# A change to a kernel

A Trainium2 kernel in Tile. Each change is traced through the code before it is run; then its result is given, and at the end why.

## The inputs

From the reference program:

~~~python
D_MODEL = 1024
BATCH = 1
SEQ = 1024
DEPTH = 2
CTX_LEN = 256
GRID_W = 64
Q_BLOCK = 128
ROPE_THETA = 10000.0
NORM_EPS = 1e-6
N_MIXERS = 2
GQA_HEADS = 16
GQA_KV_HEADS = 4
GQA_GROUP = GQA_HEADS // GQA_KV_HEADS
GQA_HEAD_DIM = 64
GQA_WIDTH = GQA_HEADS * GQA_HEAD_DIM
GQA_KV_WIDTH = GQA_KV_HEADS * GQA_HEAD_DIM
GQA_IN_COLS = 2 * GQA_KV_WIDTH + 2 * GQA_WIDTH
GQA_CTX_COLS = 2 * GQA_KV_WIDTH
MLA_HEADS = 16
MLA_NOPE = 64
MLA_ROPE = 32
MLA_V = 64
MLA_Q_LORA = 384
MLA_KV_LORA = 256
MLA_WIDTH = MLA_HEADS * MLA_V
MLA_CTX_COLS = MLA_KV_LORA + MLA_ROPE
MLA_IN_COLS = MLA_CTX_COLS + MLA_Q_LORA + MLA_WIDTH
kernel_name = "hybrid_gqa_mla_diffusion_block"
_drawn_inputs = setup_inputs
def setup_inputs(seed: int = 0) -> dict:
    key = jax.random.key(seed)
    ks = jax.random.split(key, 24)
    D = D_MODEL
    return {
        "x": _normal(ks[0], (BATCH, SEQ, D), 1.0),
        "c": _normal(ks[1], (BATCH, D), 1.0),
        "ctx": _normal(ks[2], (BATCH, CTX_LEN, D), 1.0),
        "c_ctx": _normal(ks[3], (D,), 1.0),
        "l0_w_mod": _normal(ks[4], (D, 3 * D), 0.5 * D ** -0.5),
        "l0_b_mod": _normal(ks[5], (3 * D,), 0.01),
        "l0_norm": _gain(ks[6], D),
        "l0_w_in": _normal(ks[7], (D, GQA_IN_COLS), D ** -0.5),
        "l0_q_norm": _gain(ks[8], GQA_HEAD_DIM),
        "l0_k_norm": _gain(ks[9], GQA_HEAD_DIM),
        "l0_w_out": _normal(ks[10], (GQA_WIDTH, D), GQA_WIDTH ** -0.5),
        "l1_w_mod": _normal(ks[11], (D, 3 * D), 0.5 * D ** -0.5),
        "l1_b_mod": _normal(ks[12], (3 * D,), 0.01),
        "l1_norm": _gain(ks[13], D),
        "l1_w_in": _normal(ks[14], (D, MLA_IN_COLS), D ** -0.5),
        "l1_kv_a_norm": _gain(ks[15], MLA_KV_LORA),
        "l1_w_kv_b": _normal(ks[16], (MLA_KV_LORA, MLA_HEADS * (MLA_NOPE + MLA_V)), MLA_KV_LORA ** -0.5),
        "l1_q_a_norm": _gain(ks[17], MLA_Q_LORA),
        "l1_w_q_b": _normal(ks[18], (MLA_Q_LORA, MLA_HEADS * (MLA_NOPE + MLA_ROPE)), MLA_Q_LORA ** -0.5),
        "l1_q_norm": _gain(ks[19], MLA_NOPE + MLA_ROPE),
        "l1_k_nope_norm": _gain(ks[20], MLA_NOPE),
        "l1_k_rope_norm": _gain(ks[21], MLA_ROPE),
        "l1_w_out": _normal(ks[22], (MLA_WIDTH, D), MLA_WIDTH ** -0.5),
    }
def setup_inputs(seed=0):
    import zlib
    import numpy as np
    out = dict(_drawn_inputs(seed))
    spreads = {}
    factors = {'ctx': 8.0,
     'c_ctx': 3.369,
     'l0_b_mod': 8.0,
     'l0_norm': 8.0,
     'l0_q_norm': 8.0,
     'l0_k_norm': 8.0,
     'l1_b_mod': 8.0,
     'l1_norm': 8.0,
     'l1_kv_a_norm': 8.0,
     'l1_q_a_norm': 8.0,
     'l1_w_q_b': 4.025,
     'l1_q_norm': 8.0,
     'l1_k_nope_norm': 8.0,
     'l1_k_rope_norm': 21.726}
    for name, (base, spread) in spreads.items():
        noise = np.random.default_rng([zlib.crc32(name.encode()), seed]).standard_normal(out[name].shape)
        drawn = base * np.exp(spread * noise) if base else spread * noise
        out[name] = __import__('jax').numpy.asarray(drawn.astype(out[name].dtype))
    for name, factor in factors.items():
        out[name] = (out[name] * factor).astype(out[name].dtype)
    return out
~~~

## The kernel

This version passes the check below. Parts that the changes do not touch are left out, as marked.

~~~python
from contextlib import ExitStack
import numpy as np
import concourse.bass as bass
import concourse.tile as tile
from concourse import mybir
from concourse.masks import make_identity
from concourse._compat import with_exitstack
F32 = mybir.dt.float32
F32R = mybir.dt.float32r
BF16 = mybir.dt.bfloat16
AF = mybir.ActivationFunctionType
ALU = mybir.AluOpType
# ... lines 13 to 21 left out
TL = NL // P
TT = NT // P
EPS = 1e-6
def raw(ap):
    return ap.bitcast(F32)
@with_exitstack
def hybrid_kernel(ctx: ExitStack, tc: tile.TileContext, ins: dict, out: bass.AP):
# ... lines 29 to 35 left out
    rawp = ctx.enter_context(tc.tile_pool(name="raw", bufs=3))
# ... lines 37 to 53 left out
    q1l = dram.tile([16, 96, NL], F32, name="q1l")
    k1h = dram.tile([8, P, NT], F32, name="k1h")
    k1l = dram.tile([8, P, NT], F32, name="k1l")
    qad = dram.tile([2, 3, P, NL], F32, name="qad")
    kr1h = dram.tile([32, NT], F32, name="kr1h")
    kr1l = dram.tile([32, NT], F32, name="kr1l")
    vd = [dram.tile([n, TT, P, 256], F32, name=f"vd{n}") for n in (1, 4)]
    sgd = [dram.tile([8, P, NT], F32, name="sgd0"), dram.tile([8, P, NL], F32, name="sgd1")]
    od = [dram.tile([8, P, NT], F32, name="od0"), dram.tile([8, P, NL], F32, name="od1")]
    def in_order(engine):
        return tc.manual_schedule(engines={engine})
    def split(hi, lo, src):
        act.copy(hi, src)
        dve.tensor_sub(lo, src, raw(hi))
    def mm3(ps, lh, ll, rh, rl, ks, first=True, last=True, between=None):
        ks = list(ks)
        for i, k in enumerate(ks):
            pe.matmul(ps, lhsT=lh(k), rhs=rh(k), start=first and i == 0, stop=False)
            pe.matmul(ps, lhsT=lh(k), rhs=rl(k), start=False, stop=False)
            pe.matmul(ps, lhsT=ll(k), rhs=rh(k), start=False, stop=last and i == len(ks) - 1)
            if between is not None:
                between(i)
    def staged(items, *stages):
        items = list(items)
        held = {}
        for t in range(len(items) + len(stages) - 1):
            for j, stage in enumerate(stages):
                i = t - j
                if 0 <= i < len(items):
                    held[i] = stage(items[i], held.get(i))
    def later(item, held):
        return held
    def rstd_of(small, ss, n, tag):
        w = ss.shape[-1]
        ms = small.tile([P, w], F32, name=tag + "_ms", tag=tag + "_ms")
        dve.tensor_scalar(ms, ss, 1.0 / n, EPS, op0=ALU.mult, op1=ALU.add)
        rs = small.tile([P, w], F32, name=tag + "_rs", tag=tag + "_rs")
        pool.tensor_tensor(rs, ms, mhalf[:, :w], op=ALU.pow)
        return rs
    def ring_pair(dtype=F32R):
        a = ring.tile([P, 4096], dtype, name="wa", tag="wa")
        b = ring.tile([P, 4096], dtype, name="wb", tag="wb")
        return a, b
    lo_turn = [0]
    def sub_any(lo, a, b, share):
        lo_turn[0] += 1
        eng = dve if share and lo_turn[0] % share == 0 else pool
        eng.tensor_sub(lo, a, b)
    def load_weight(w, kt, c0, cols, share=2, slot=None, todo=None):
        a, b = slot or ring_pair()
        wh = a[:, : kt * cols].rearrange("p (k n) -> p k n", n=cols)
        wl = b[:, : kt * cols].rearrange("p (k n) -> p k n", n=cols)
        src = w[:, c0:c0 + cols].rearrange("(k p) n -> p k n", p=P)
        wid = min(cols, 1024)
        step = max(1, 1024 // cols)
        for k in range(0, kt, step):
            for c in range(0, cols, wid):
                n = min(step, kt - k)
                def piece(k=k, n=n, c=c):
                    r = rawp.tile([P, 1024], F32, name="wraw", tag="wraw")
# ... lines 114 to 124 stand in the diff
    fold = const.tile([P, 2], F32, name="fold")
    colsT = const.tile([P, 2, 32], F32, name="colsT")
    A = [const.tile([P, KT, 2], F32, name=f"A{i}") for i in range(2)]
    Bv = [const.tile([P, KT, 2], F32, name=f"B{i}") for i in range(2)]
    def cond_setup(sb, ps):
        rows = sb.tile([P, 1024], F32, name="condrows", tag="xt")[:16, :P]
        sp.dma_start(rows[0:8, :], ins["c"][0].rearrange("(a p) -> a p", p=P))
        sp.dma_start(rows[8:16, :], ins["c_ctx"].rearrange("(a p) -> a p", p=P))
        dve.reduce_sum(fold, ident.rearrange("p (j i) -> p i j", j=4)[:, 0:2, :], axis=AX.X)
        t = ps.tile([P, 512], F32, name="tp", tag="tp")[:, :16]
        pe.transpose(t, rows, ident[:16, :16])
        th = const.tile([P, 16], F32, name="condth")
        act.activation(th, t, AF.Tanh, scale=0.5)
        u = const.tile([P, 16], F32, name="condu")
        dve.scalar_tensor_tensor(u, th, 1.0, t, op0=ALU.add, op1=ALU.mult)
        dve.tensor_scalar(s32[:, :, 0:2], u.rearrange("p (j k) -> p k j", k=KT), 0.5, None, op0=ALU.mult)
    def cols_setup(sb, ps):
        rows = sb.tile([P, 1024], F32, name="colrows", tag="xt")[:64, :P]
        for l in range(2):
            sp.dma_start(rows[32 * l:32 * l + 24, :], ins[f"l{l}_b_mod"].rearrange("(a p) -> a p", p=P))
            sp.dma_start(rows[32 * l + 24:32 * l + 32, :], ins[f"l{l}_norm"].rearrange("(a p) -> a p", p=P))
        t = ps.tile([P, 512], F32, name="tp", tag="tp")[:, :64]
        pe.transpose(t, rows, ident[:64, :64])
        dve.tensor_copy(colsT, t.rearrange("p (l j) -> p l j", l=2))
    def mod_sections(which, pool_of, bufs, rowp, ps_mod, ps_tp, lag):
        plan = {}
        at_step = 0
        for l, sec, half in which:
            st = {}
            w = ins[f"l{l}_w_mod"]
            cs = slice(half * 512, half * 512 + 512)
            for k in range(KT):
                def load(k=k, st=st, w=w, c0=sec * D + half * 512):
                    st[k] = pool_of.tile([P, 512], F32, name="mraw", tag="mraw", bufs=bufs)
                    sp.dma_start(st[k], w[k * P:(k + 1) * P, c0:c0 + 512])
                plan.setdefault(at_step, []).append(load)
                at_step += 1
                if k % 4 == 3:
                    def mult(ks=range(k - 3, k + 1), st=st):
                        if ks[0] == 0:
                            st["pm"] = ps_mod.tile([P, 512], F32, name="pm", tag="pm")
                        for q in ks:
                            c = 32 * (q % 4)
                            pe.matmul(st["pm"][c:c + 32, :], lhsT=s32[:, q, :], rhs=st.pop(q), start=q < 4, stop=q >= 4)
                    plan.setdefault(at_step - 1 + lag, []).append(mult)
            def rows(st=st, half=half):
                st["row"] = rowp.tile([P, 512], F32, name="modrow", tag="w512")
                (act.copy if half else dve.tensor_copy)(st["row"], st["pm"])
            def end(st=st, l=l, sec=sec, half=half, cs=cs):
                if sec == 2:
                    brow = rowp.tile([P, 512], F32, name="modbrow", tag="w512")[:2, :]
                    for r in range(2):
                        sp.dma_start(brow[r:r + 1, :],
                                     ins[f"l{l}_b_mod"][2 * D + cs.start:2 * D + cs.stop].rearrange("(o n) -> o n", o=1))
                    pg = ps_tp.tile([P, 512], F32, name="tp", tag="tp")[:2, :]
                    pe.matmul(pg, lhsT=fold, rhs=st["row"], start=True, stop=True)
                    dve.tensor_add(brow, pg, brow)
                    sp.dma_start(gated[l][:, cs], brow)
                    return
                t = ps_tp.tile([P, 512], F32, name="tp", tag="tp")
# ... lines 185 to 197 left out
            last = at_step - 1 + lag
            plan.setdefault(last, []).append(rows)
            plan.setdefault(last + min(lag, 2), []).append(end)
        for t in range(max(plan) + 1):
            for fn in plan.get(t, ()):
                fn()
            yield
    def drain(gen):
        for _ in gen:
            pass
    def norm_rows(xt, small):
        junk = small.tile([P, D], BF16, name="junk", tag="junk", bufs=1)
        ss = small.tile([P, 1], F32, name="xss", tag="xss")
        act.activation(junk, xt, AF.Square, accum_out=ss)
        rs = rstd_of(small, ss, D, "x")
        dve.tensor_scalar(xt, xt, rs, None, op0=ALU.mult)
    def modulate(l, pair, xs, hT, ps_tp, tmpp, share=2, k2s=range(KT // 2)):
        cond = 1 if pair == 4 else 0
        hh, hl = hT[cond]
        cs = slice(0, 256) if cond else slice(pair * 256, pair * 256 + 256)
        for k2 in k2s:
            t = ps_tp.tile([P, 512], F32, name="tp", tag="tp")
            for kk in range(2):
                for j in range(2):
                    k = 2 * k2 + kk
                    pe.transpose(t[:, kk * 256 + j * P: kk * 256 + (j + 1) * P], xs[j][:, k * P:(k + 1) * P], ident)
            h = tmpp.tile([P, 512], F32, name="hmod", tag="w512")
            for kk in range(2):
                k = 2 * k2 + kk
                dve.tensor_scalar(h[:, kk * 256:(kk + 1) * 256], t[:, kk * 256:(kk + 1) * 256],
                                  A[l][:, k, cond:cond + 1], Bv[l][:, k, cond:cond + 1], op0=ALU.mult, op1=ALU.add)
            hv = h.rearrange("p (k n) -> p k n", k=2)
            hi = hh[:, 2 * k2:2 * k2 + 2, cs]
            act.copy(hi, hv)
            sub_any(hl[:, 2 * k2:2 * k2 + 2, cs], hv, raw(hi), share)
    def h_cols(hT, tt):
        hh, hl = hT[0 if tt < TL else 1]
        cs = slice((tt % TL) * P, (tt % TL + 1) * P)
        return (lambda k: hh[:, k, cs]), (lambda k: hl[:, k, cs])
    def alloc_hT(st, name, n):
        tiles = st.enter_context(tc.tile_pool(name=name, bufs=1, reuse_waits="tile"))
        return tiles.tile([P, KT, n], F32R, name="hh"), tiles.tile([P, KT, n], F32R, name="hl")
    def gate_slice(l, c, m, s0, n, w, hT, ps_mm, wk):
        hh, hl = hT[0 if s0 < NL else 1]
        hs = slice(s0 % NL, s0 % NL + n)
        ms = slice(m * P, (m + 1) * P)
        ps = ps_mm.tile([P, 512], F32, name="mm", tag="mm")
        mm3(ps[:, :n], lambda k: w[0][:, k, ms], lambda k: w[1][:, k, ms],
            lambda k: hh[:, k, hs], lambda k: hl[:, k, hs], range(KT))
        th = wk.tile([P, 512], F32, name="gth", tag="w512")
        act.activation(th[:, :n], ps[:, :n], AF.Tanh, scale=0.5)
        dve.scalar_tensor_tensor(th[:, :n], th[:, :n], 1.0, ps[:, :n], op0=ALU.add, op1=ALU.mult)
        sp.dma_start(sgd[l][4 * c + m, :, s0:s0 + n], th[:, :n])
    class Attention:
        def __init__(self, l, units, ops):
            self.l, self.units, self.ops = l, units, ops
            self.state = {}
            self.vcache = {}
            self.kcache = {}
            self.sm = sm_pool
            self.step = 0
            self.deferred = []
            self.totals = []
            self.started = 0
            self.done = 0
            self.todo = []
            self.spare = None
            self.last_lat = [u for u in units if u["kind"] == "lat"][-1]
        def open_early(self, st):
            l = self.l
            pad(st.enter_context(tc.tile_pool(name=f"lead{l}", bufs=1, side="right", reuse_waits="tile")), 512)
            self.kp = st.enter_context(tc.tile_pool(name=f"kp{l}", bufs=self.ops["kbufs"], side="right", reuse_waits="tile"))
            self.qp = st.enter_context(tc.tile_pool(name=f"qp{l}", bufs=self.ops["qbufs"], side="right", reuse_waits="tile"))
            self.ps_m = st.enter_context(tc.tile_pool(name=f"psm{l}", bufs=2, space=PSUM, side="right", reuse_waits="tile"))
        def open_late(self, st, stp):
            l = self.l
            self.op = st.enter_context(tc.tile_pool(name=f"op{l}", bufs=3 - l, reuse_waits="tile"))
            if not l:
                self.qp2 = stp.enter_context(tc.tile_pool(name="qp0b", bufs=1, reuse_waits="tile"))
            self.vp = stp.enter_context(tc.tile_pool(name=f"vp{l}", bufs=1 + l, reuse_waits="tile"))
            self.pp = stp.enter_context(tc.tile_pool(name=f"pp{l}", bufs=3, reuse_waits="tile"))
            self.ap = stp.enter_context(tc.tile_pool(name=f"ap{l}", bufs=2, reuse_waits="tile"))
            self.rd = st.enter_context(tc.tile_pool(name=f"rd{l}", bufs=4, space=DRAM))
            self.ps_s = stp.enter_context(tc.tile_pool(name=f"pss{l}", bufs=2, space=PSUM, reuse_waits="tile"))
            self.ps_o = stp.enter_context(tc.tile_pool(name=f"pso{l}", bufs=2, space=PSUM, reuse_waits="tile"))
        def load_v(self, u):
            key, w = u["vg"], self.ops["vw"]
            if key not in self.vcache:
                v = self.vp.tile([P, TT, w], F32, name="v", tag="v")
                c0 = key[1]
                sp.dma_start(v, vd[self.l][key[0]].rearrange("t p n -> p t n")[:, :, c0:c0 + w])
                self.vcache[key] = v
            return self.vcache[key]
        def do_max(self, u, step):
            s = self.state[id(u)]
            kind, i, n = step
            m = self.ps_m.tile([P, 512], F32, name="mx", tag="mx")
            if kind == "lat":
                pe.matmul(m, lhsT=s["mq"][:, i * P:(i + 1) * P], rhs=s["mk"][:, n * 512:(n + 1) * 512], start=True, stop=True)
                dve.reduce_max(s["m"][:, i, n:n + 1], m, axis=AX.X)
            else:
                for a in range(2):
                    q = 2 * i + a
                    pe.matmul(m[:, a * 256:(a + 1) * 256], lhsT=s["mq"][:, q * P:(q + 1) * P],
                              rhs=s["mk"][:, NL:NT], start=True, stop=True)
                dve.reduce_max(s["m"][:, 2 * i:2 * i + 2, 2 if u["kind"] == "lat" else 0], m.rearrange("p (a b) -> p a b", a=2), axis=AX.X)
        def do_shift(self, u):
            s = self.state[id(u)]
            if u["kind"] == "lat":
                m = self.sm.tile([P, 8], F32, name="m1", tag="m1")
                dve.reduce_max(m, s["m"], axis=AX.X)
            else:
                m = s["m"][:, :, 0]
            def turn():
                t = self.spare
                if t is None:
                    t = self.ps_m.tile([P, 512], F32, name="mx", tag="mx")
                t = t[:8, 256:384]
                pe.transpose(t, m, ident)
# ... lines 317 to 323 stand in the diff
            lat = u["kind"] == "lat"
            s["m"] = self.sm.tile([P, 8, 3 if lat else 1], F32, name="m", tag="m" if lat else "mc")
            self.state[id(u)] = s
            if lat:
                self.todo += [(u, ("lat", i, n)) for i in range(8) for n in range(2)]
            self.todo += [(u, ("ctx", i, 0)) for i in range(4)]
            self.started += 1
        def maxima(self, upto, limit):
            while self.done < upto:
                if not self.todo and self.started < min(limit, len(self.units)):
                    self.start_unit()
                if not self.todo:
                    break
                u, m = self.todo.pop(0)
                self.done += 1
                self.do_max(u, m)
                if m[:2] == ("ctx", 3):
                    self.do_shift(u)
        def do_scores(self, u, kt, p, between):
            s = self.state[id(u)]
            ps = self.ps_s.tile([P, 1024], F32, name="st", tag="st")
            prods = self.ops["scores"](s, kt)
            for j, (lh, rf) in enumerate(prods):
                for n in range(2):
                    if (2 * j + n) % len(prods) == 0:
                        between()
                    pe.matmul(ps[:, n * 512:(n + 1) * 512], lhsT=lh, rhs=rf(n),
                              start=(j == 0), stop=(j == len(prods) - 1))
            act.activation(p, ps, AF.Exp, scale=self.ops["scale"])
        def pair_sum(self, p2):
            t = self.ap.tile([P, 1024], F32, name="acd", tag="acd")
            for n in range(2):
                ns = slice(n * 512, n * 512 + 512)
                dve.reduce_sum(t[:, ns], p2.rearrange("p a n -> p n a")[:, ns, :], axis=AX.X)
            return t
        def add_up(self, u, parts, last):
            s = self.state[id(u)]
            held = s.setdefault("parts", [])
            for b in parts:
                held.append(b)
                if len(held) == 1:
                    s["sum"] = b
                    continue
                a = s["sum"]
                t = self.ap.tile([P, 1024], F32, name="acp", tag="acp") if len(held) == 2 else a
                pool.tensor_add(t, a, b)
                s["sum"] = t
            s["total"] = ([s["sum"]] if held else []) + last
        def do_av(self, u, group, ps):
            s = self.state[id(u)]
            kts = u["kts"]
            if group[0] == kts[0]:
                s["av"] = self.ps_o.tile([P, 512], F32, name="av", tag="av")
                s["v"] = self.load_v(u)
            for kt, p in zip(group, ps):
                for n in range(2):
                    pe.matmul(s["av"][64 * n:64 * n + 64, :], lhsT=s["v"][:, kt, u["vc"]:u["vc"] + 64],
                              rhs=p[:, n * 512:(n + 1) * 512], start=kt == kts[0], stop=kt == kts[-1])
            if group[-1] == kts[-1]:
                self.finish(u)
                self.spare = s["av"]
        def later(self, *stages):
            for gap, fn in stages:
                self.deferred.append((self.step + gap, fn))
        def run_deferred(self, upto):
            due = sorted((d for d in self.deferred if d[0] <= upto), key=lambda d: d[0])
            self.deferred = [d for d in self.deferred if d[0] > upto]
            for d in due:
                d[1]()
        def finish(self, u):
            l, op, sm = self.l, self.op, self.sm
            s = self.state.pop(id(u))
            lat = u["kind"] == "lat"
            o = op.tile([P, 512], F32, name="os", tag="os")
            act.copy(o, s["av"])
            rb = op.tile([P, 512], F32, name="rb", tag="rb")
            sg = op.tile([P, 512], F32, name="sg", tag="sg")
            def parts(dst):
                if lat:
                    r = slice(64 * u["par"], 64 * u["par"] + 64)
                    return [(slice(64 * n, 64 * n + 64), dst[u["pair"], r, 512 * n:512 * n + 512], lambda t: t)
                            for n in range(2)]
                g = u["g"]
                return [(slice(0, P), dst[2 * g:2 * g + 2, :, NL:].rearrange("a p n -> p a n"),
                         lambda t: t.rearrange("p (a n) -> p a n", a=2))]
            for rows, src, view in parts(sgd[l]):
                sp.dma_start(view(sg[rows, :]), src)
            rrow = self.rd.tile([2, 512], F32, name="rrow", tag="rrow")
            cs = sm.tile([P, 8], F32, name="cs", tag="cs")
            def total_up():
                t = s["av"]
                for i, part in enumerate(s["total"]):
                    for q in range(4):
                        pe.matmul(t[32 * q:32 * q + 32, :256], lhsT=twos, rhs=part[:, q * 256:q * 256 + 256],
                                  start=i == 0, stop=i == len(s["total"]) - 1)
                act.copy(rb[:, :256], t[:, :256])
                for q in range(4):
                    sp.dma_start(cs[32 * q:32 * q + 32, :], rb[32 * q:32 * q + 1, :256])
            def invert():
                cr = sm.tile([P, 8], F32, name="cr", tag="cr")
                dve.reciprocal(cr, cs)
                sp.dma_start(rrow.rearrange("o (a b) -> (o a) b", b=8), cr)
            def spread():
                for n in range(2):
                    sp.dma_start(rb[64 * n:64 * n + 64, :], rrow[n:n + 1, :].broadcast_to([64, 512]))
            def scale():
                pool.tensor_mul(rb, rb, sg)
                pool.tensor_mul(o, o, rb)
            def store():
                for rows, dst, view in parts(od[l]):
                    sp.dma_start(dst, view(o[rows, :]))
            def total():
                total_up()
                self.later((3, invert), (5, spread), (8, scale), (10, store))
            self.totals.append(total)
        def run(self, lead, ahead, extra, tail, every):
            groups = []
            for t, u in enumerate(self.units):
# ... lines 442 to 448 stand in the diff
                        for v in self.units[t:t + 2]:
                            self.load_v(v)
                        while self.started < min(t + 1 + ahead, len(self.units)):
                            self.start_unit()
                    p2s = [self.pp.tile([P, 2, 1024], F32, name="p", tag="p") for _ in range(len(kts) // 2)]
                    ps = [p2[:, a, :] for p2 in p2s for a in range(2)]
                    if len(kts) % 2:
                        ps.append(self.pp.tile([P, 1024], F32, name="p1", tag="p1", bufs=2))
                    def one_more():
                        nonlocal count
                        count += 1
                        self.maxima(count, t + 1 + ahead)
                    for i, kt in enumerate(kts):
                        self.run_deferred(self.step)
                        self.do_scores(u, kt, ps[i], one_more)
                        self.step += 1
                    if final:
                        tail()
                    if final:
                        self.add_up(u, ps[:len(kts) // 3 * 2], ps[len(kts) // 3 * 2:])
                    elif len(kts) == 5:
                        self.add_up(u, ps[:2] + [ps[4], self.pair_sum(p2s[1])], [])
                    else:
# ... lines 472 to 480 stand in the diff
        def flush(self):
            self.run_deferred(1 << 30)
    def fetch_o(l, tt, r, ks):
        cs = slice(tt * P, (tt + 1) * P)
        sp.dma_start(r.rearrange("p (k n) -> p k n", n=P)[:, ks, :], od[l][ks, :, cs].rearrange("k p n -> p k n"))
    def fetch_first(l, n):
        rs = [rawp.tile([P, D], F32, name="oraw", tag="wraw") for _ in range(n)]
        for tt, r in enumerate(rs):
            fetch_o(l, tt, r, slice(0, KT - 1))
        return rs
    def out_proj(l, ws, resid, sink, nt, op, xp, gp, ps_y, first, started, by_half):
        gb = {}
        together = len(first)
        def load(tt):
            oh = op.tile([P, KT, P], F32R, name="oh", tag="oh")
            ol = op.tile([P, KT, P], F32R, name="ol", tag="ol")
            xt = xp.tile([P, D], F32, name="xt", tag="xt")
            ys = [ps_y.tile([P, 512], F32, name="y", tag="mm") for _ in range(2)]
            return oh, ol, xt, ys
        def load_x(tt, t):
            cond = 0 if tt < TL else 1
            if cond not in gb:
                gb[cond] = gp.tile([P, D], F32, name="gb", tag="gb")
                sp.dma_start(gb[cond], gated[l][cond:cond + 1, :].broadcast_to([P, D]))
            sp.dma_start(t[2], resid(tt))
        def split_o(t, r, ks):
            oh, ol = t[:2]
            rv = r.rearrange("p (k n) -> p k n", n=P)[:, ks, :]
            act.copy(oh[:, ks, :], rv)
            dve.tensor_sub(ol[:, ks, :], rv, raw(oh[:, ks, :]))
        def mult(t, ks, first, last):
            oh, ol, xt, ys = t
            for n in range(2):
                wh, wl = ws[n]
                mm3(ys[n], lambda k: oh[:, k, :], lambda k: ol[:, k, :],
                    lambda k: wh[:, k, :], lambda k: wl[:, k, :], ks, first, last)
        def add(tt, t):
            oh, ol, xt, ys = t
            cond = 0 if tt < TL else 1
            for n in range(2):
                ns = slice(n * 512, (n + 1) * 512)
                yt = op.tile([P, 512], F32, name="yt", tag="yt")
                dve.tensor_mul(yt, ys[n], gb[cond][:, ns])
                (dve if n else pool).tensor_add(xt[:, ns], xt[:, ns], yt)
                if tt == nt - 1 and by_half:
                    sink(tt, xt, ns)
            if not (tt == nt - 1 and by_half):
                sink(tt, xt)
        ready = [load(tt) for tt in range(together)]
        for tt, t in enumerate(ready):
            split_o(t, first[tt], slice(0, KT - 1))
        started()
        for tt, t in enumerate(ready):
            fetch_o(l, tt, first[tt], slice(KT - 1, KT))
            split_o(t, first[tt], slice(KT - 1, KT))
        for tt, t in enumerate(ready):
            load_x(tt, t)
        for t in ready:
            mult(t, range(KT - 1), True, False)
        for tt in range(together):
            mult(ready[tt], range(KT - 1, KT), False, True)
# ... lines 542 to 580 left out
    with tc.tile_pool(name="modw", bufs=1, reuse_waits="tile") as mp:
        gen = mod_sections(((0, 0, 0), (0, 1, 0), (0, 0, 1), (0, 1, 1)), mp, 12, wk, ps_mod, ps_tp, 0)
        with in_order(mybir.EngineType.PE):
# ... lines 584 to 651 left out
    def head_store(qn, nh, tt, dst_h, dst_l, pair0):
# ... lines 653 to 659 left out
        cs = slice(tt * P, (tt + 1) * P)
        sp.dma_start(dst_h[pair0:pair0 + npair, :, cs].rearrange("a p n -> p a n"), raw(th[:, :npair, :]))
        sp.dma_start(dst_l[pair0:pair0 + npair, :, cs].rearrange("a p n -> p a n"), raw(tl[:, :npair, :]))
    def proj_tile(tt, w, cols, between=None):
        part = begun.pop(tt, None)
# ... lines 665 to 667 left out
    def kv_stage(tt, _):
# ... lines 669 to 673 left out
        act.copy(v[:, :256], ps[:, 256:512])
# ... lines 675 to 702 left out
    def l0_load(u, at):
        kp = at.kp
# ... lines 705 to 707 left out
        if g not in at.kcache:
            KA = kp.tile([P, NT], F32R, name="KA", tag="KA")
            KB = kp.tile([65, NT], F32R, name="KB", tag="KB")
            sp.dma_start(raw(KA[0:64, :]), k0h[g // 2, r, :])
            sp.dma_start(raw(KA[64:128, :]), k0l[g // 2, r, :])
            sp.dma_start(raw(KB[0:64, :]), k0h[g // 2, r, :])
            pool.memset(raw(KB[64:65, :]), -1.0)
            at.kcache[g] = dict(KA=KA, KB=KB)
        KA, KB = at.kcache[g]["KA"], at.kcache[g]["KB"]
        qp = at.qp if at.started % 4 < 3 else at.qp2
        QA = qp.tile([P, NL], F32R, name="QA", tag="QA")
        QB = qp.tile([65, NL], F32R, name="QB", tag="QB")
        if lat:
            h = u["h"]
            r = slice(64 * (h % 2), 64 * (h % 2) + 64)
            for j in range(2):
                sp.dma_start(raw(QA[64 * j:64 * j + 64, :]), q0h[h // 2, r, :NL])
            sp.dma_start(raw(QB[0:64, :]), q0l[h // 2, r, :NL])
        else:
            for par in range(2):
                r = slice(64 * par, 64 * par + 64)
                cs = slice(512 * par, 512 * par + 512)
                sh = q0h[2 * g:2 * g + 2, r, NL:].rearrange("a p n -> p a n")
                sl = q0l[2 * g:2 * g + 2, r, NL:].rearrange("a p n -> p a n")
                for j in range(2):
                    sp.dma_start(raw(QA[64 * j:64 * j + 64, cs]).rearrange("p (a n) -> p a n", a=2), sh)
                sp.dma_start(raw(QB[0:64, cs]).rearrange("p (a n) -> p a n", a=2), sl)
# ... lines 735 to 754 left out
    at = Attention(0, units, dict(scale=0.125, load=l0_load, scores=l0_scores, kbufs=2, qbufs=3, vw=256))
# ... lines 756 to 758 left out
    at.open_early(stE)
    at.start_unit()
    with tc.tile_pool(name="wkg0b", bufs=2, **right) as wkg:
        for m in range(4):
            for s0 in range(0, NT, 512):
                gate_slice(0, 1, m, s0, min(512, NT - s0), wg1, hT, ps_mm, wkg)
                if m or s0 == 1024:
                    at.maxima(at.done + 4, 2)
                at.step += 1
                at.run_deferred(at.step)
# ... lines 769 to 773 left out
    at.open_late(stL, stLP)
    first = []
    at.run(28, 3, pieces, lambda: first.extend(fetch_first(0, 2)), 2)
# ... lines 777 to 784 left out
    with ExitStack() as st:
# ... lines 786 to 794 left out
        def flush(upto):
            while len(hold) >= upto and hold:
                pair, xs = hold.pop(0)
# ... lines 798 to 808 left out
        def started0():
            at.flush()
# ... lines 811 to 840 left out
    with ExitStack() as st:
# ... lines 842 to 855 left out
        def kv_compress(tt, _):
# ... lines 857 to 869 left out
            if tt < TL:
                r_ = kn[:, 256:288]
                t2 = small.tile([P, 2, 2, 8], F32, name="krt2", tag="krt2")
                rv = r_.rearrange("p (a s d) -> p a s d", a=2, s=2)
                sv = sinB[:, tt, :].rearrange("p (a s d) -> p a s d", a=2, s=2)
                for s_ in range(2):
                    pool.tensor_mul(t2[:, :, s_, :], rv[:, :, 1 - s_, :], sv[:, :, s_, :])
# ... lines 877 to 880 left out
        def kv_latent(tt, kn):
            cs = slice(tt * P, (tt + 1) * P)
# ... lines 883 to 892 left out
            sp.dma_start(kr1h[:, cs], raw(a))
            sp.dma_start(kr1l[:, cs], raw(b))
# ... lines 895 to 898 left out
        def kv_expand(tt, kv):
            kvh, kvl = kv
            held, todo = [], []
            for g2 in range(2):
# ... lines 903 to 917 left out
                act.copy(v, psv)
# ... lines 919 to 924 left out
        def kv_store(tt, held):
            cs = slice(tt * P, (tt + 1) * P)
            for g2 in range(2):
# ... lines 928 to 935 left out
                dve.scalar_tensor_tensor(tl, tv, w_kn, raw(th), op0=ALU.mult, op1=ALU.subtract)
                sp.dma_start(k1h[4 * g2:4 * g2 + 4, :, cs].rearrange("a p n -> p a n"), raw(th))
                sp.dma_start(k1l[4 * g2:4 * g2 + 4, :, cs].rearrange("a p n -> p a n"), raw(tl))
        with in_order(mybir.EngineType.DVE):
            staged(range(TT), kv_compress, kv_latent, later, later, kv_expand, kv_store)
    stc.close()
    def l1_load(u, at):
        qp, kp = at.qp, at.kp
# ... lines 944 to 949 left out
        sp.dma_start(raw(KH[0:64, :]), k1h[h // 2, r, :])
        sp.dma_start(raw(KH[64:96, :]), kr1h)
        pool.memset(raw(KH[96:97, :]), -1.0)
        sp.dma_start(raw(QH[0:96, :]), q1h[h])
        sp.dma_start(raw(KL[0:64, :]), k1l[h // 2, r, :])
        sp.dma_start(raw(KL[64:96, :]), kr1l)
        sp.dma_start(raw(QL), q1l[h])
# ... lines 957 to 968 left out
    at = Attention(1, units, dict(scale=float(96 ** -0.5), load=l1_load, scores=l1_scores,
                                  kbufs=3, qbufs=3, vw=128))
    stE = ExitStack()
    with ExitStack() as st:
# ... lines 973 to 998 left out
        def q_latent(tt, qn):
            cs = slice(tt * P, (tt + 1) * P)
# ... lines 1001 to 1006 left out
            sp.dma_start(qad[0, :, :, cs].rearrange("a p n -> p a n"), raw(qah))
            sp.dma_start(qad[1, :, :, cs].rearrange("a p n -> p a n"), raw(qal))
            return qah, qal
        def q_fetch(tt, _):
            cs = slice(tt * P, (tt + 1) * P)
            qah = latp.tile([P, 3, P], F32R, name="qah", tag="qah")
            qal = latp.tile([P, 3, P], F32R, name="qal", tag="qal")
            sp.dma_start(raw(qah), qad[0, :, :, cs].rearrange("a p n -> p a n"))
            sp.dma_start(raw(qal), qad[1, :, :, cs].rearrange("a p n -> p a n"))
            return qah, qal
        def q_expand(tt, c, w, lat):
            qah, qal = lat
            held = []
            for q4 in range(2):
                ns = slice(384 * q4, 384 * q4 + 384)
                ps = ps_mm.tile([P, 512], F32, name="mm", tag="mm")
                mm3(ps[:, :384], lambda k: qah[:, k, :], lambda k: qal[:, k, :],
                    lambda k: w[0][:, k, ns], lambda k: w[1][:, k, ns], range(3))
                sq = wk.tile([P, 512], F32, name="sq", tag="w512")
                act.activation(sq[:, :384], ps[:, :384], AF.Square)
                ss = small.tile([P, 4], F32, name="qss", tag="qss")
                dve.reduce_sum(ss, sq[:, :384].rearrange("p (h d) -> p h d", d=96), axis=AX.X)
                rs = rstd_of(small, ss, 96, "q")
                pv = ps[:, :384].rearrange("p (h d) -> p h d", d=96)
                t1 = wk.tile([P, 512], F32, name="t1", tag="w512")
                t1v = t1[:, :384].rearrange("p (h d) -> p h d", d=96)
                dve.tensor_tensor(t1v, pv, cwq[:, tt, :].unsqueeze(1).broadcast_to([P, 4, 96]), op=ALU.mult)
                t2 = small.tile([P, 4, 2, 2, 8], F32, name="qt2", tag="qt2")
                p5 = pv[:, :, 64:96].rearrange("p h (a s d) -> p h a s d", a=2, s=2)
                sv = swq[:, tt, :].rearrange("p (a s d) -> p a s d", a=2, s=2)
                for s_ in range(2):
                    dve.tensor_tensor(t2[:, :, :, s_, :], p5[:, :, :, 1 - s_, :],
                                      sv[:, :, s_, :].unsqueeze(1).broadcast_to([P, 4, 2, 8]), op=ALU.mult)
                pool.tensor_add(t1v[:, :, 64:96], t1v[:, :, 64:96], t2.rearrange("p h a s d -> p h (a s d)"))
                dve.tensor_tensor(t1v, t1v, rs.unsqueeze(2).broadcast_to([P, 4, 96]), op=ALU.mult)
                held.append(t1)
            return held
        def q_store(tt, c, held):
            cs = slice(tt * P, (tt + 1) * P)
            for q4 in range(2):
                h0 = 8 * c + 4 * q4
                tp = ps_tp.tile([P, 512], F32, name="tp", tag="tp")
                for j in range(4):
                    pe.transpose(tp[:96, j * P:(j + 1) * P], held[q4][:, j * 96:(j + 1) * 96], ident)
                th = sg2.tile([P, 4, P], F32R, name="th", tag="th")
                tl = sg2.tile([P, 4, P], F32R, name="tl", tag="tl")
                split(th[:96], tl[:96], tp[:96, :].rearrange("p (a n) -> p a n", n=P))
                sp.dma_start(q1h[h0:h0 + 4, :, cs].rearrange("a p n -> p a n"), raw(th[:96]))
                sp.dma_start(q1l[h0:h0 + 4, :, cs].rearrange("a p n -> p a n"), raw(tl[:96]))
        wqb = [load_weight(ins["l1_w_q_b"], 3, 0, 768,
                           slot=[wqp.tile([P, 2304], F32R, name=n) for n in ("wqa1", "wqb1")])]
        wg = load_weight(w_in1, KT, 672, 512)
        slices = [(m, s0) for m in range(4) for s0 in (0, 512)]
        def expand(c):
            return lambda tt, lat: q_expand(tt, c, wqb[c], lat)
        def store(c):
            return lambda tt, held: q_store(tt, c, held)
        def gate(plan):
            def fn(tt, held):
                for _ in range(plan[tt]):
                    gate_slice(1, 0, *todo_g.pop(0), 512, wg, hT, ps_mm, wk)
                return held
            return fn
        todo_g = list(slices)
        staged(range(TL), q_compress, q_latent, later, expand(0), gate((0, 0, 0, 0, 0, 1, 1, 1)), later, store(0))
        wqb.append(load_weight(ins["l1_w_q_b"], 3, 768, 768))
        wg1 = load_weight(w_in1, KT, 1184, 512)
        staged(range(TL), q_fetch, expand(1), gate((0, 1, 0, 1, 0, 1, 1, 1)), store(1))
    stQ.close()
    stT.close()
    at.open_early(stE)
    with tc.tile_pool(name="wkg1", bufs=4, **right) as wkg:
# ... lines 1079 to 1085 stand in the diff
    stP.close()
    stl.close()
    pieces = []
    wo = [load_weight(ins["l1_w_out"], KT, 512 * n, 512, 0, todo=pieces) for n in range(2)]
    stL, stLP = ExitStack(), ExitStack()
    at.open_late(stL, stLP)
    first = []
    at.run(28, 2, pieces, lambda: first.extend(fetch_first(1, 3)), 1)
    stLP.close()
    stE.close()
    with ExitStack() as st:
        op = st.enter_context(tc.tile_pool(name="opp1", bufs=4, **right))
        xp = st.enter_context(tc.tile_pool(name="xpp1", bufs=3, **right))
        gp = st.enter_context(tc.tile_pool(name="gp1", bufs=1, **right))
        ps_y = st.enter_context(tc.tile_pool(name="psy1", bufs=6, **rpsum))
        def sink1(tt, xt, ns=slice(0, D)):
            sp.dma_start(out[0, tt * P:(tt + 1) * P, ns], xt[:, ns])
        def started1():
            at.flush()
            stL.close()
        out_proj(1, wo, lambda tt: x1d[tt * P:(tt + 1) * P, :], sink1, TL, op, xp, gp, ps_y, first, started1, True)
_INS = ["x", "c", "ctx", "c_ctx", "l0_w_mod", "l0_b_mod", "l0_norm", "l0_w_in", "l0_q_norm", "l0_k_norm", "l0_w_out",
        "l1_w_mod", "l1_b_mod", "l1_norm", "l1_w_in", "l1_kv_a_norm", "l1_w_kv_b", "l1_q_a_norm", "l1_w_q_b",
        "l1_q_norm", "l1_k_nope_norm", "l1_k_rope_norm", "l1_w_out"]
def _rope(rot_dim):
    f = np.float32
    row = np.repeat(np.arange(NL // 64, dtype=f), 64)
    col = np.tile(np.arange(64, dtype=f), NL // 64)
    axis = rot_dim // 2
    inv = np.power(f(10000.0), -np.arange(0, axis, 2, dtype=f) / f(axis)).astype(f)
    ar, ac = row[:, None] * inv[None, :], col[:, None] * inv[None, :]
    ang = np.concatenate([ar, ar, ac, ac], axis=-1).astype(f)
    sign = np.repeat(np.array([-1, 1, -1, 1], dtype=f), rot_dim // 4)
    return np.cos(ang).astype(f), (np.sin(ang) * sign).astype(f)
def kernel(**inputs):
    import concourse.bacc as _bacc
    from concourse.bass_utils import run_bass_kernel_spmd as _run
    nc = _bacc.Bacc("TRN2", target_bir_lowering=False, num_devices=1)
    arrays, aps = {}, {}
    feed = {name: np.ascontiguousarray(inputs[name]) for name in _INS}
    for i, d in enumerate((64, 32)):
        feed[f"rope_cos{i}"], feed[f"rope_sin{i}"] = _rope(d)
    for name, a in feed.items():
        arrays[f"in_{name}"] = a
        aps[name] = nc.dram_tensor(f"in_{name}", a.shape, mybir.dt.from_np(a.dtype), kind="ExternalInput").ap()
    out = nc.dram_tensor("out_0", (1, NL, D), F32, kind="ExternalOutput").ap()
    with tile.TileContext(nc) as tc:
        hybrid_kernel(tc, aps, out)
    r = _run(nc, [arrays], core_ids=[0])
    return r.results[0]["out_0"]
~~~

## The check

Each version is built for the chip and then run in the instruction-level simulator with its race detector on. The run must end, and the outputs must be finite and agree with the reference within bounds. A version can fail by a data race, a semaphore race, a deadlock, NaN or inf, wrong values, a read of memory that it has not written, or a refusal by the build. The simulator fills memory that was never written with NaN and refuses most reads of bytes that still belong to an earlier tile. Tile gives a tile its slot at its first write; tiles of one tag take their slots in the order in which the code first writes them, while other ready work may be reordered; a deadlock over slots is found when the kernel is built.

## Change 1, to the kernel above

~~~diff
--- before.py
+++ after.py
@@ -114,11 +114,13 @@
                     rv = r[:, : n * wid].rearrange("p (k n) -> p k n", n=wid)
                     ks, cs = slice(k, k + n), slice(c, c + wid)
                     sp.dma_start(rv, src[:, ks, cs])
-                    for j in range(n):
-                        act.copy(wh[:, k + j, cs], rv[:, j, :])
-                        sub_any(wl[:, k + j, cs], rv[:, j, :], raw(wh[:, k + j, cs]), share)
+                    def parts():
+                        for j in range(n):
+                            act.copy(wh[:, k + j, cs], rv[:, j, :])
+                            sub_any(wl[:, k + j, cs], rv[:, j, :], raw(wh[:, k + j, cs]), share)
+                    return parts
                 if todo is None:
-                    piece()
+                    piece()()
                 else:
                     todo.append(piece)
         return wh, wl
@@ -317,7 +319,7 @@
                 r = self.sm.tile([8, P], F32R, name="crow", tag="crow", bufs=2)
                 dve.tensor_copy(r, t)
                 sp.dma_start(raw(s["crow"]), raw(r))
-            self.later((2, turn))
+            self.later((2 if self.spare else 3, turn))
         def start_unit(self):
             u = self.units[self.started]
             s = self.ops["load"](u, self)
@@ -442,7 +444,8 @@
                 n = min(5, len(u["kts"]))
                 groups += [(t, u, u["kts"][i:i + n]) for i in range(0, len(u["kts"]), n)]
             count = lead
-            with tc.manual_schedule(engines={mybir.EngineType.PE, mybir.EngineType.DVE}):
+            parts = None
+            with tc.manual_schedule(engines={mybir.EngineType.PE, mybir.EngineType.DVE, mybir.EngineType.Activation}):
                 for g, (t, u, kts) in enumerate(groups):
                     final = g == len(groups) - 1
                     if kts[0] == u["kts"][0]:
@@ -472,9 +475,11 @@
                         self.add_up(u, ps, [])
                     while self.totals:
                         self.totals.pop(0)()
+                    if g % every == every - 1:
+                        if parts:
+                            parts()
+                        parts = extra.pop(0)() if extra else None
                     self.do_av(u, kts, ps)
-                    if extra and g % every == every - 1:
-                        extra.pop(0)()
                 while self.totals:
                     self.totals.pop(0)()
             self.run_deferred(self.step)
@@ -1079,7 +1084,7 @@
         at.start_unit()
         for c, m, s0 in [(0, *v) for v in todo_g] + [(1, *v) for v in slices]:
             gate_slice(1, c, m, s0, 512, (wg, wg1)[c], hT, ps_mm, wkg)
-            if at.step > 1:
+            if at.step > 2:
                 at.maxima(at.done + 6, 2)
             at.step += 1
             at.run_deferred(at.step)
~~~

### Trace

1. The hunks, in diff order.
- `load_weight`: `piece()` now issues only the DMA into a `wraw` tile (pool `raw`, 3 slots) and returns `parts`, which does the `act.copy` into `wh` and the subtraction into `wl`. The immediate path becomes `piece()()`.
- `do_shift`: `turn` is deferred by 3 steps when `self.spare` is unset, else by 2. `turn` writes an `mx` or spare bank, `crow`, and then `s["crow"]` by DMA.
- `run`: Activation joins the engines held in program order, and a local `parts` is added.
- `run`: every `every` groups the pending `parts` is called, then the next piece's DMA is issued, all before `do_av`.
- Layer 1 gate loop: `at.step > 1` becomes `at.step > 2`.

2. `load_weight` closures. Does `parts` see another piece's variables later? `rv`, `ks` and `cs` are locals of each `piece` call, and `k` and `n` are bound by defaults. `wh` and `wl` belong to each `load_weight` call. With `piece()()` the operations and their order are as before. The engines and operands are unchanged. This closes on `def piece(k=k, n=n, c=c)`.

3. Are all output weights split before `out_proj`? With cols 512, `wid` is 512 and `step` is 2, so k = 0, 2, 4, 6 gives 4 pieces per call and 8 pieces over two calls.
- Layer 1 has `every` 1: g=0 issues piece 0 with nothing pending. g=1 splits piece 0 and issues piece 1. g=7 issues piece 7. g=8 splits piece 7 and sets `parts` to None.
- Layer 0 has `every` 2: pieces go out at g=1, 3, ..., 15, and the last split is at g=17.
- The 16 latent heads with 10 key tiles each give 32 groups in each layer, so both finish well before the end. No split is lost.

4. `wraw` slots. Could the later split leave `fetch_first` waiting? At most one piece is pending, and a new one is issued only after the previous `parts()`, so two of three slots serve the pipeline. `tail()` runs only in the final group, when `parts` is already None. `fetch_first(1, 3)` then needs 3 slots, whose former readers have all been issued. No cycle arises here.

5. Activation order. In one group the order is the five `Exp` activations, `total_up` copies if due, the piece copies, then `finish`'s `act.copy(o, s["av"])`. The piece copies wait for a DMA issued `every` groups earlier, and that DMA waits for a raw slot freed by copies earlier still. `Exp` waits for PE scores already ahead of it and for `p` slots, released once `do_av` on PE and the sums on Pool and DVE of earlier groups have read them. Nothing printed makes an earlier Activation instruction wait for a later one.

6. Layer 0 timing of `turn`. `self.spare` is None during the gate loop. It has 4 × 3 = 12 iterations with `at.step` 0 to 11. Maxima start at iteration 2 (`s0 == 1024`) with 4 per trip.
- Unit 0 has 16 + 4 = 20 maxima, done at iteration 6, so `turn` is due at 6 + 3 = 9. `run_deferred(9)` comes at the end of iteration 8.
- Unit 1 ends at iteration 11, so `turn` is due at 14. `run` starts with step 12, and unit 1's scores start at step 22.
- Both land before their readers. Layer 0 keeps its order.

7. Layer 1: how many gate iterations are there? `slices` has 4 × 2 = 8 entries. The first plan `(0, 0, 0, 0, 0, 1, 1, 1)` pops 3 and the second `(0, 1, 0, 1, 0, 1, 1, 1)` pops 5, so `todo_g` is empty. The loop runs the 8 entries with c = 1. `at.step` begins at 0, and iteration i sees `at.step == i`.

8. Layer 1 maxima before the change. `at.step > 1` holds from i=2: done is 6, 12, 18 at i=2, 3, 4. At i=5 the twentieth is reached, so `do_shift` runs at step 5 and `turn` is due at 7. At the end of i=6 `at.step` is 7 and `run_deferred(7)` runs it. `s["crow"]` is written inside the gate loop.

9. Layer 1 after the change. `at.step > 2` holds from i=3: done is 6 at i=3, 12 at i=4, 18 at i=5. At i=6 the twentieth maximum, `("ctx", 3, 0)`, calls `do_shift` with `self.step == 6`. Layer 1's `Attention` is new, so `spare` is None and the gap is 3: due at 9. The same trip starts unit 1 and reaches 24. At i=7 done is 30. The loop's last call is `run_deferred(8)`, and 9 <= 8 is false. `turn` is still deferred when the loop ends.

10. Does anything run it before the first score? Between the loop and `at.run(28, 2, ...)` stand `load_weight` with `todo`, and `open_late`, which opens pools only. In `run` the first group loads `v` and starts units. Then `self.run_deferred(self.step)` with step 8 skips the entry due at 9, and `self.do_scores(u, kt, ps[i], one_more)` issues the score matmuls of key tile 0. `one_more` calls `maxima`, which does not run deferred work. Only then `self.step += 1` makes 9, and the next trip runs `turn`. Its write comes after the first reads in the code, so dependency tracking makes it a write after a read and cannot put it first.

11. Who writes the shift row otherwise? `l1_load` fills `QH[0:96, :]` from `q1h` and sets `KH[96:97, :]` to -1.0, the multiplier of a subtracted row. The only printed writer of `s["crow"]` is `sp.dma_start(raw(s["crow"]), raw(r))`. The lines that bind `crow` and form the layer 1 products are left out, but the -1.0 in row 96 of `KH` has a partner only in row 96 of `QH`. It is the first unit, so this `QH` tile has had no write to that row: its bytes are unwritten or an earlier tile's, since the pool opens where others closed.

12. Remaining lead. Done 30 exceeds the start count 28, so unit 1's maxima merely resume a little later; its 40th comes after 12 calls, well before its first scores at step 18. The `if self.spare` test reads a tile's truth value, which the printed lines do not define. In the gate loop it is None.

13. Weighing. The pieces and the Activation order close. The certain fault is unit 0 of layer 1: the later maxima start and the longer gap together push `turn` from 7 to 9, past the first scores at 8. Every schedule meets it. The forecast is a read of the shift row of `QH` before any write to it, ahead of any NaN that would flow into the exponentials.

Verdict before the run: it reads memory that it has not written, or goes out of bounds (chance of passing: 4 in 100).

### Result

The version read memory that it had not written, or went out of bounds.

~~~text
RuntimeError: Attempt to read data for sbuf tensor QH_11259 (id: 1660) accessed memory that's potentially conflicting with
  - wqa1_9385 (line 1062, id: 1300)
~~~

## Trying a fix

Steps 9 to 11 found this: the read of QH_11259 (id 1660) hits bytes still belonging to wqa1_9385 (line 1062, id 1300), the closed query-weight tile. `turn` must be due by 8, so `do_shift` by step 5. Seven maxima per trip supply that and keep both changed lines.

~~~diff
--- before.py
+++ after.py
@@ -1086,5 +1086,5 @@
             gate_slice(1, c, m, s0, 512, (wg, wg1)[c], hT, ps_mm, wkg)
             if at.step > 2:
-                at.maxima(at.done + 6, 2)
+                at.maxima(at.done + 7, 2)
             at.step += 1
             at.run_deferred(at.step)
~~~

Done becomes 7, 14, 21 at i=3, 4, 5, so the twentieth maximum calls `do_shift` at step 5. The gap of 3 makes `turn` due at 8, which the last `run_deferred(8)` meets before any score. Unit 1 starts at i=5, as before the change, and 35 maxima stay below the former 36; its fortieth still comes after 12 calls, due by 16 against scores at 18. The remaining risk is a fault in the new Activation order that this one hid. Chance of passing: 86 in 100.

The patched version passed the check.

The run confirms the patch; the patched version was not run on a chip. It cures the fault: `turn` falls due at 8 and is issued at the gate loop's last call, with no step to spare. It gives up only the trip's six maxima, now seven, and keeps both changed lines. Layer 0's loop needs no mending. The new Activation order passed in this one combination and was not tested alone.

## Why change 1 failed

The deciding rule comes from the code and the message: a deferred write must be issued before its reader, and the simulator refuses most reads of bytes that still belong to an earlier tile. The kernel before the change had an earlier start and a shorter gap: shift at 5, due at 7. Either one alone would have kept `turn` due by 8; the change took away both. A chip would be harmed too: the matmul would take stale bytes as the shift, and the real row would be written only after that read.

The trace in hindsight. The trace's forecast was right, and by the true cause. Steps 9 and 10 decided it, and their numbers hold on a recount.

Step 3's "32 groups in each layer" rests on left-out unit lists; layer 0 also has context units, which `l0_load` serves in its else branch. Step 5's "five `Exp` activations" is a guess for those units. Step 11 inferred the row from the -1.0 in row 96 of `KH`, since the binding of `crow` is left out; the message supports it by naming the tile. Step 12's doubt about `if self.spare` is settled: layer 0 evaluates it with a tile set, and the build went on to layer 1.

The try's forecast held too. The patched version meets the last call exactly, and its count for unit 1 stands: `do_scores` calls `between()` twice per key tile however many products there are, so 12 calls take six steps and `turn` is due at 16, before scores at 18.

To carry over. When a change delays the start of work or lengthens a deferral counted in steps, recompute the due step of each unit, the first one of each layer above all, and compare it with the last `run_deferred` before its first reader. Two such delays add up.
